# A change to a kernel

A Trainium2 kernel in raw Bass. Each change is traced through the code before it is run; then its result is given, and at the end why.

## The inputs

From the reference program:

~~~python
D_MODEL = 1024
BATCH = 1
SEQ = 256
DEPTH = 2
N_A_LAYERS = DEPTH // 2
N_B_LAYERS = DEPTH - N_A_LAYERS
MLSTM_HEADS = 4
MLSTM_INNER = 2 * D_MODEL
MLSTM_HEAD_DIM = MLSTM_INNER // MLSTM_HEADS
CONV_WIDTH = 4
MLSTM_CHUNK = 128
ATTN_HEADS = 16
ATTN_HEAD_DIM = D_MODEL // ATTN_HEADS
MOBA_BLOCK = 256
MOBA_TOPK = 3
MOBA_QCHUNK = 32
N_EXPERTS = 16
N_GROUPS = 4
EXPERTS_PER_GROUP = N_EXPERTS // N_GROUPS
MOE_TOPK = 2
D_FF_EXPERT = 512
MOE_ROW_BLOCK = 256
DEEPNORM_ALPHA = (2.0 * DEPTH) ** 0.25
DEEPNORM_BETA = (8.0 * DEPTH) ** -0.25
LN_EPS = 1e-5
N_MOD_PER_LAYER = 6
D_FF = 2816
FFN_RESID = 0.5
EPS = 1e-6
GM_WIDTH = 512
GM_GROUPS = 4
GM_GROUP_DIM = GM_WIDTH // GM_GROUPS
GM_CHUNK = 128
MLA_HEADS = 8
MLA_Q_RANK = 384
MLA_KV_RANK = 256
MLA_NOPE = 64
MLA_ROPE = 32
MLA_QK_DIM = MLA_NOPE + MLA_ROPE
MLA_V = 64
MLA_WIDTH = MLA_HEADS * MLA_V
ROPE_THETA = 10000.0
Q_BLOCK = 128
SSD_HEADS = 8
SSD_HEAD_DIM = 64
SSD_INNER = SSD_HEADS * SSD_HEAD_DIM
SSD_GROUPS = 2
def setup_inputs(seed=0):
    out = dict(first_inputs(seed))
    for name, value in second_inputs(seed + 1).items():
        if name != "x":
            out[name + "_2"] = value
    return out
def setup_inputs(seed=0):
    import zlib
    import numpy as np
    out = dict(_drawn_inputs(seed))
    spreads = {}
    factors = {'a_gn_g': 8.0,
     'a_skip': 8.0,
     'gm_v_norm_2': 7.39,
     'mla_q_norm_2': 8.0,
     'mla_kv_norm_2': 5.56,
     'mla_q_gain_2': 8.0,
     'mla_k_gain_2': 8.0,
     'ssd_conv_b_2': 3.019}
    for name, (base, spread) in spreads.items():
        noise = np.random.default_rng([zlib.crc32(name.encode()), seed]).standard_normal(out[name].shape)
        drawn = base * np.exp(spread * noise) if base else spread * noise
        out[name] = __import__('jax').numpy.asarray(drawn.astype(out[name].dtype))
    for name, factor in factors.items():
        out[name] = (out[name] * factor).astype(out[name].dtype)
    return out
~~~

## The kernel

This version passes the check below. Parts that the changes do not touch are left out, as marked.

~~~python
from contextlib import ExitStack
import numpy as np
import concourse.bass as bass
from concourse import mybir
F32 = mybir.dt.float32
F32R = mybir.dt.float32r
I32 = mybir.dt.int32
ALU = mybir.AluOpType
ACT = mybir.ActivationFunctionType
AX = mybir.AxisListType
P = 128
T = 256
TT = T // P
D = 1024
DC = D // P
DEPTH = 2
# ... lines 17 to 33 left out
FF = 2816
# ... lines 35 to 55 left out
WSLOTS = 4
# ... lines 57 to 64 left out
HB = 128
SLOTS = 64
PAIRS = NE // 2
# ... lines 68 to 71 left out
BODY = 4
STEPS = FF // HB
WBUFS = 3
# ... lines 75 to 85 left out
class Signal:
    def __init__(self, sem):
        self.sem, self.seen = sem, {}
    def upto(self, who, n=1):
        self.seen[who] = self.seen.get(who, 0) + n
        return self.seen[who]
def build(nc, A, out):
    ctx = ExitStack()
    with ctx:
        def sb(name, shape, dt=F32):
            return ctx.enter_context(nc.sbuf_tensor(name, shape, dt))
# ... lines 97 to 102 stand in the diff
            pass
        x_hi = sb("x_hi", [P, DC, T])
        with nc.sbuf_tensor("ada_parts", [P, DC * T], F32) as ada_parts:
            pass
        x_lo = sb("x_lo", [P, DC, T])
        with nc.sbuf_tensor("SQ", [P, DC, T], F32) as SQ:
# ... lines 109 to 111 left out
        ident = sb("ident", [P, P])
# ... lines 113 to 138 left out
        eps_rms = sb("eps_rms", [P, 1])
        one_c = sb("one_c", [P, 1])
        nrm = sb("nrm", [P, 2, T])
        sm = sb("sm", [P, 540])
        with nc.sbuf_tensor("arena", [P, 18904], F32) as arena:
            pass
        with ExitStack() as overlay:
            def part(name, shape):
                return overlay.enter_context(nc.sbuf_tensor(name, shape, F32))
# ... lines 148 to 151 left out
        with ExitStack() as overlay:
            wt_mix = [part(name, [P, 2, DC * P]) for name in ("wx_hi", "wx_lo")]
        with ExitStack() as overlay:
            part("before_w_in", [P, 12336])
# ... lines 156 to 163 stand in the diff
        sg = sb("sg", [P, 2, T])
        bank = [ctx.enter_context(nc.psum_tensor(f"bank{i}", [P, 512], F32)) for i in range(4)]
        yacc = [ctx.enter_context(nc.psum_tensor(f"yacc{i}", [P, 512], F32)) for i in range(4)]
        def ysum(m):
            return yacc[m // 2][:, (m % 2) * T:(m % 2 + 1) * T]
        def view(off, *shape, parts=P):
            n = int(np.prod(shape))
            v = arena[0:parts, off:off + n]
            if len(shape) == 2:
                return v.rearrange("p (a b) -> p a b", a=shape[0])
            if len(shape) == 3:
                return v.rearrange("p (a b c) -> p a b c", a=shape[0], b=shape[1])
            return v
        col = {}
        for t, rows in enumerate(TABLE):
# ... lines 179 to 182 left out
        def vec(name, i):
            t, r = col[name]
            return pcol[:, t, r + i:r + i + 1]
# ... lines 186 to 192 left out
        bank_full = [sem(f"bank_full{i}") for i in range(4)]
        bank_drained = [sem(f"bank_drained{i}") for i in range(4)]
# ... lines 195 to 198 left out
        out_landed = sem("out_landed")
# ... lines 200 to 206 left out
        x_ready = Signal(sem("x_ready"))
        sum_ready = Signal(sem("sum_ready"))
        centered = Signal(sem("centered"))
        squared = Signal(sem("squared"))
# ... lines 211 to 223 left out
        hsq_ready = Signal(sem("hsq_ready"))
        router_exp = Signal(sem("router_exp"))
# ... lines 226 to 234 stand in the diff
        y0_summed = sem("y0_summed")
        y1_summed = sem("y1_summed")
        sum_done = sem("sum_done")
        part_scattered = sem("part_scattered")
        normed = Signal(sem("normed"))
        wt_hi_ready, wt_lo_ready = sem("wt_hi_ready"), sem("wt_lo_ready")
        x_hi_ready, x_lo_ready = Signal(sem("x_hi_ready")), Signal(sem("x_lo_ready"))
# ... lines 242 to 250 left out
        down_done = Signal(sem("down_done"))
# ... lines 252 to 275 left out
        uses = {}
        freed = []
        tags = []
        def bank_of(name):
            return bank[uses[name] % 4]
        def full(name):
            k = uses[name]
            return bank_full[k % 4], k // 4 + 1
        def drained(name):
            k = uses[name]
            return bank_drained[k % 4], k // 4 + 1
# ... lines 287 to 295 left out
        def pair_drained(l, i, odd, step):
            b, n = pair_use(l, i, odd, step)
            return bank_drained[b], n + 1
        def pair_bank(l, i, odd, step):
            return bank[pair_use(l, i, odd, step)[0]]
        def pair_drain_sem(l, i, odd, step):
            return bank_drained[pair_use(l, i, odd, step)[0]]
# ... lines 303 to 309 left out
                pair(PAIRS // 2 - 1, odd)
# ... lines 311 to 321 stand in the diff
            tiles = [(f"m{l}.{tag}{m}", f"m{l}.{unit}", DC, cols, m % 4)
                     for tag, unit, cols, ms in (("cq", "cq", QR, range(3)), ("ckv", "ckv", KVR + ROPE, range(2)),
                                                 ("xbc", "xbc0", 512, range(4)), ("xbc", "xbc1", 512 + SH, range(4, 8)),
                                                 ("u", "u", GMW, range(4)), ("z", "z", SI, range(4))) for m in ms]
            split[f"mix{l}"] = first, tiles
            first += len(tiles)
            tiles = []
# ... lines 329 to 335 stand in the diff
        xin = view(512, TT, D)
# ... lines 337 to 393 left out
        Ph = [view(O2 + 3072 + 512 * i, TT, T) for i in range(2)]
# ... lines 395 to 401 stand in the diff
            mm = nc.tensor.matmul
            def fill(name):
                k = len(uses)
                uses[name] = k
                if k >= 4:
                    pe.wait_ge(bank_drained[k % 4], k // 4)
                return bank[k % 4]
            def filled(name, ins):
                ins.then_inc(bank_full[uses[name] % 4], 1)
# ... lines 411 to 427 left out
            def part_product(phase, q, hi, lo, fresh=False):
                first, tiles = split[phase]
                name, _, n, _, _ = tiles[q]
                b = fill(name)
                for i, (w, x) in enumerate(((0, hi), (1, hi), (0, lo))):
                    if i < 2:
                        pe.wait_ge((wt_hi_ready, wt_lo_ready)[i], first + q + 1)
                    w = part_tile(w, phase, q)
                    for k in range(n):
                        if fresh and i != 1:
                            ready = x_lo_ready if i else x_hi_ready
                            pe.wait_ge(ready.sem, ready.upto("pe"))
# ... lines 440 to 445 stand in the diff
                b = fill(name)
                for k in range(n):
                    if fresh is not None:
                        pe.wait_ge(fresh.sem, fresh.upto("pe"))
                    if moved is not None:
                        pe.wait_ge(*drained(f"{moved}{k}"))
                    last = mm(b[:, 0:T], ones[:, :], src[:, k, :], start=(k == 0), stop=(k == n - 1))
                filled(name, last)
# ... lines 454 to 601 left out
                head_out(h)
# ... lines 603 to 642 stand in the diff
                    down(0, j, first=(j == 0))
                with pe.Fori(1, turns) as i:
                    for j in range(BODY):
                        up(i, j + 1)
                        down(i, j)
                for j in range(rest):
# ... lines 649 to 656 stand in the diff
            def routing(l):
                b = fill(f"logits{l}")
# ... lines 659 to 883 left out
            layer_norm("ln10")
# ... lines 885 to 894 stand in the diff
                def token_major(name, i, w, src, n):
                    b = fill(name)
                    for k in range(w.shape[1]):
# ... lines 898 to 1015 left out
                for n in range(NB):
                    for hf in range(2):
                        weights(f"{t}g{n}.{hf}", wait=False)
# ... lines 1019 to 1025 left out
                    for m in range(DC):
                        part_product(f"merge{l}", q, y_hi, y_lo)
                        q += 1
                for hf in range(2):
# ... lines 1030 to 1046 stand in the diff
        def _(act):
            f = nc.scalar.activation
            def evac(name, dst, src=None, func=ACT.Copy, last=True, **kw):
                act.wait_ge(*full(name))
                ins = f(dst, bank_of(name)[0:dst.shape[0], 0:T] if src is None else src, func, **kw)
                if last:
                    ins.then_inc(drain_sem(name), 1)
            for t, rows in enumerate(TABLE):
# ... lines 1055 to 1059 left out
                if t == 0:
# ... lines 1061 to 1063 left out
                    f(cT[:, :, :], pcol[:, t_c, r_c:r_c + DC].unsqueeze(2).broadcast_to([P, DC, 32]), ACT.Silu).then_inc(c_ready, 1)
# ... lines 1065 to 1069 left out
            def conv_silu(m, dst, bias, n):
                act.wait_ge(conv_summed.sem, conv_summed.upto("act"))
                f(dst[:, m, :], dst[:, m, :], ACT.Silu, bias=vec(bias, n)).then_inc(conv_ready.sem, 1)
            def high(phase, q):
                first, tiles = split[phase]
                if q >= len(tiles):
                    return
                u = tags.index(tiles[q][1])
# ... lines 1078 to 1084 stand in the diff
                f(x_hi[:, k, :].bitcast(F32R), H[:, k, :], ACT.Copy).then_inc(x_hi_ready.sem, 1)
            for q in range(WBUFS):
                high("w_in", q)
# ... lines 1088 to 1134 left out
            f(hsq, hm, ACT.Square).then_inc(hsq_ready.sem, 1)
            evac(f"gvar{NH - 1}", nrm[:, 0, :], func=ACT.Sqrt, scale=1.0 / DH, bias=eps_ln[:, :])
            def squares(fresh, moved=None):
                for k in range(DC):
                    if moved is None:
                        act.wait_ge(fresh.sem, fresh.upto("act"))
                    else:
                        act.wait_ge(*drained(f"{moved}{k}"))
                    f(SQ[:, k, :], X[:, k, :], ACT.Square).then_inc(squared.sem, 1)
            def layer_norm(tag, outs):
                squares(centered)
                evac(f"{tag}.var", nrm[:, 0, :], func=ACT.Sqrt, scale=1.0 / D, bias=eps_ln[:, :])
                for n, (dst, ready) in enumerate(outs):
                    for k in range(DC):
# ... lines 1149 to 1157 stand in the diff
                for n in range(2 * TT):
                    i, half = divmod(n, 2)
                    evac(f"ht{l}.{n}", Htok[:, i, :, half * (P // 2):(half + 1) * (P // 2)],
                         bank_of(f"ht{l}.{n}")[:, :].rearrange("p (c k) -> p k c", k=DC))
            def moe(l):
# ... lines 1163 to 1177 left out
                with act.If(flag > 0):
                    act.wait_ge(over_filled[l], 1)
                    f(gT, bank[0][0:NE, 0:T], ACT.Copy).then_inc(over_moved[l], 1)
# ... lines 1181 to 1183 left out
                            .then_inc(over_moved[l], 1)
                    with act.Fori(0, NE) as e:
# ... lines 1186 to 1192 stand in the diff
                    act.wait_ge(w_landed[u % WSLOTS], i * 48 + 48 * (u // WSLOTS + 1))
# ... lines 1194 to 1217 stand in the diff
                    step(0, j)
                with act.Fori(1, turns) as i:
                    for j in range(BODY):
                        step(i, j)
                for j in range(rest):
                    step(turns, j, min(2, rest - 1 - j))
# ... lines 1224 to 1260 left out
            attention("moba", AH, oa, projected)
            layer_norm("ln10", [(H, h_ready)])
# ... lines 1263 to 1276 stand in the diff
                    high(f"mix{l}", m + 2)
                    evac(f"{t}cq{m}", cq[:, m, :], last=False)
# ... lines 1279 to 1358 left out
                for n in range(NB):
                    for m in range(DC):
# ... lines 1361 to 1363 left out
                        if m == 0:
# ... lines 1365 to 1371 left out
                            if n:
                                act.wait_ge(*full(f"{t}br{n - 1}.{DC - 1}"))
                            f(y_hi[:, :, :].bitcast(F32R), (yA, yB, yC)[n], ACT.Copy).then_inc(y_hi_ready.sem, 1)
                    for m in range(DC):
                        high(f"merge{l}", q + WBUFS)
                        q += 1
                        if n == NB - 1:
                            act.wait_ge(merged_ready.sem, merged_ready.upto("act"))
                            f(x_hi[:, m, :].bitcast(F32R), merged[:, m, :], ACT.Copy).then_inc(x_hi_ready.sem, 1)
# ... lines 1381 to 1391 stand in the diff
            tt, ts, stt = v.tensor_tensor, v.tensor_scalar, v.scalar_tensor_tensor
            steps = [0]
            def link(ins):
                ins.then_inc(dve_steps, 1)
                steps[0] += 1
                dve.wait_ge(dve_steps, steps[0])
            def moved(name, ins):
                ins.then_inc(drain_sem(name), 1)
            def rows(ap, n):
                return ap.unsqueeze(1).broadcast_to([ap.shape[0], n, ap.shape[1]])
# ... lines 1402 to 1412 left out
            def finish_ada(n0, n1):
# ... lines 1414 to 1418 left out
                for g in range(0, 4 * ADA_UNITS, 3 * DC):
                    first, end = max(g + DC, c0), min(g + 3 * DC, c1)
# ... lines 1421 to 1441 left out
            def low(phase, q):
                first, tiles = split[phase]
                if q < len(tiles):
                    dve.wait_ge(wt_hi_ready, first + q + 1)
                    tt(part_tile(1, phase, q).bitcast(F32R), raw_tile(phase, q), part_tile(0, phase, q),
                       ALU.subtract).then_inc(wt_lo_ready, 1)
# ... lines 1448 to 1558 left out
            def layer_norm(tag, layer, s, outs=()):
# ... lines 1560 to 1602 left out
                for m in range(DC):
                    last = ts(X[:, m, :], X[:, m, :], lnv[:, 5, m:m + 1], None, ALU.add)
# ... lines 1605 to 1617 stand in the diff
                gate, e, selp = s3(0, TT, NE), s3(32, TT, NE), s3(200, TT, NE)
                top, tot = sm[:, 192:194], sm[:, 194:196]
                dve.wait_ge(*full(f"logits{l}"))
# ... lines 1621 to 1667 left out
            def moe(l):
# ... lines 1669 to 1678 left out
                def pair(i, odd):
                    last_pair = isinstance(i, int) and 2 * i + odd == PAIRS - 1
                    if not last_pair:
                        first = isinstance(i, int) and 2 * i + odd == 0
# ... lines 1683 to 1695 left out
                    v.tensor_copy(ye[:, 0:512], pair_bank(l, i, odd, "d0")[:, :]) \
                        .then_inc(pair_drain_sem(l, i, odd, "d0"), 1)
# ... lines 1698 to 1700 left out
                with dve.If(flag > 0):
                    blocks = FE // HB
                    dve.wait_ge(over_moved[l], NE // 2 + 1)
                    with dve.Fori(0, NE) as e:
                        for n in range(blocks):
                            dve.wait_ge(over_silu[l], e * blocks + n + 1)
                            tt(sgw_o, sg_o, gbc[:, bass.ds(e, 1), :].rearrange("p a t -> p (a t)"), ALU.mult) \
                                .then_inc(over_scaled[l], 1)
# ... lines 1709 to 1715 stand in the diff
                    tt(w_lo[:, j % 2, part, :].bitcast(F32R),
# ... lines 1717 to 1730 stand in the diff
                        for part in range(2):
# ... lines 1732 to 1744 stand in the diff
                    step(0, j)
# ... lines 1746 to 1750 left out
            def attention(tag, heads, score):
# ... lines 1752 to 1754 left out
                def scores(h):
                    name, c, S = f"{tag}.s{h}", 64 + 8 * (h % 2), Ss[h % 2]
                    dve.wait_ge(*full(name))
# ... lines 1758 to 1804 left out
            layer_norm("ln10", 1, 0, [(H, *modulation(1, 1), h_ready)])
# ... lines 1806 to 1826 stand in the diff
                dve.wait_ge(pad_cleared.sem, pad_cleared.upto("dve"))
                x8, a8, u8 = sm[:, 128:144], sm[:, 144:160], sm[:, 160:176]
                dtv, da = sm[:, 416:432].rearrange("p (i h) -> p i h", i=TT), sm[:, 432:448].rearrange("p (i h) -> p i h", i=TT)
                for name, src, n, gain, r in (("cq", cq, 3, "qn", 0), ("ckv", ckv, 2, "kvn", 1)):
                    dve.wait_ge(*drained(f"{t}{name}ms"))
# ... lines 1832 to 1935 left out
                for n in range(NB):
# ... lines 1937 to 1943 left out
                    for m in range(DC):
                        name, gate = f"{t}br{n}.{m}", sig[n % 2][:, m, :]
                        dve.wait_ge(*full(name))
# ... lines 1947 to 1956 left out
                        low(f"merge{l}", q + WBUFS)
# ... lines 1958 to 1970 stand in the diff
            def slot_free(u):
                if u >= WSLOTS:
                    sp.wait_ge(*freed[u - WSLOTS])
            def load(tag, *pieces):
# ... lines 1975 to 1979 left out
                for n, (src, k) in enumerate(pieces):
                    cols = src.shape[1]
# ... lines 1982 to 1987 left out
            def swiglu(tag, sources):
                u0, d0 = nxt[0], freed[nxt[0]][1] - 1
                assert tags[u0] == f"{tag}.0"
                def step(i, j):
                    u = (u0 + j) % WSLOTS
                    wg, wu, wd = sources(i, j)
                    o = DC * HB
                    for n, src in enumerate((wg, wu)):
                        sp.dma_start(wring[:, u, n * o:(n + 1) * o].rearrange("p (k n) -> p k n", k=DC), src) \
                            .then_inc(w_landed[u], 16)
                    sp.dma_start(wring[:, u, 2 * o:2 * o + D], wd).then_inc(w_landed[u], 16)
                turns, rest = swiglu_turns(STEPS)
                for j in range(BODY):
                    slot_free(u0 + j)
                    step(0, j)
                with sp.Fori(1, turns) as i:
                    for j in range(BODY):
                        sp.wait_ge(w_lo_ready[2], i * BODY + (d0 + j + 1 - BODY))
                        step(i, j)
                for j in range(rest):
                    sp.wait_ge(w_lo_ready[2], turns * BODY + d0 + j + 1 - BODY)
                    step(turns, j)
                nxt[0] += STEPS
# ... lines 2011 to 2087 left out
            for n in range(2):
                cols = slice(n * 512, (n + 1) * 512)
# ... lines 2090 to 2093 left out
            for l in range(DEPTH):
# ... lines 2095 to 2107 left out
                    load(f"{t}br{n}", (A["w_branch_2"][l, n], 4))
                for hf in range(2):
# ... lines 2110 to 2120 stand in the diff
            n_steps = [0]
            def link(ins):
                ins.then_inc(pool_steps, 1)
                n_steps[0] += 1
                pool.wait_ge(pool_steps, n_steps[0])
# ... lines 2126 to 2148 left out
            g.affine_select(out=alibi[:, :, :], in_=alibi[:, :, :], compare_op=ALU.is_ge, fill=NEG, **r_less_c)
            g.iota(slot_no[:, :], pattern=[[1, SLOTS]], base=1, channel_multiplier=0,
# ... lines 2151 to 2156 stand in the diff
                                    part_tile(0, f"mix{l}", q), ALU.subtract).then_inc(wt_lo_ready, 1)
_INS = ['x', 'c', 'w_ada', 'b_ada', 'ln_g', 'ln_b', 'a_w_in', 'a_conv_w', 'a_conv_b', 'a_wq', 'a_wk', 'a_wv', 'a_w_if',
# ... lines 2159 to 2178 left out
~~~

## The check

Each version is built for the chip and then run in the instruction-level simulator with its race detector on. The run must end, and the outputs must be finite and agree with the reference within bounds. A version can fail by a data race, a semaphore race, a deadlock, NaN or inf, wrong values, a read of memory that it has not written, or a refusal by the build. The simulator fills memory that was never written with NaN and refuses most reads of bytes that still belong to an earlier tile.

## Change 1, to the kernel above

~~~diff
--- before.py
+++ after.py
@@ -97,6 +97,8 @@
         def sem(name):
             return ctx.enter_context(nc.semaphore(name))
         wring = sb("wring", [P, WSLOTS, WCOLS])
+        with nc.sbuf_tensor("Xt", [P, TT, D], F32) as Xt:
+            pass
         X = sb("X", [P, DC, T])
         H = sb("H", [P, DC, T])
         with nc.sbuf_tensor("H2", [P, DC, T], F32) as H2:
@@ -156,8 +158,7 @@
             wt_w_in = [part(name, [P, WBUFS, DC * P]) for name in ("wi_hi", "wi_lo")]
         w_hi = sb("w_hi", [P, 2, 3, DC * HB])
         w_lo = sb("w_lo", [P, 2, 3, DC * HB])
-        h_hi = sb("h_hi", [P, DC, T])
-        h_lo = sb("h_lo", [P, DC, T])
+        h_split = sb("h_split", [P, DC, 2, T])
         hid_hi = sb("hid_hi", [P, 2, T])
         hid_lo = sb("hid_lo", [P, 2, T])
         hid = sb("hid", [P, T])
@@ -226,9 +227,17 @@
         route_ready = Signal(sem("route_ready"))
         silu_ready = Signal(sem("silu_ready"))
         h_mix_ready = Signal(sem("h_mix_ready"))
-        h_ffn_ready = Signal(sem("h_ffn_ready"))
         h_hi_ready = Signal(sem("h_hi_ready"))
-        h_lo_ready = Signal(sem("h_lo_ready"))
+        xt_ready = sem("xt_ready")
+        squares_summed = Signal(sem("squares_summed"))
+        std_ready = Signal(sem("std_ready"))
+        rstd_ready = Signal(sem("rstd_ready"))
+        rows_scaled = Signal(sem("rows_scaled"))
+        rbc_ready = Signal(sem("rbc_ready"))
+        right_ready = sem("right_ready")
+        gate_ready = sem("gate_ready")
+        hid_split = sem("hid_split")
+        o_summed = sem("o_summed")
         w_hi_ready, w_lo_ready = ([sem(f"{name}_{part}_ready") for name in ("gate", "up", "down")]
                                   for part in ("hi", "lo"))
         hid_ready = sem("hid_ready")
@@ -311,11 +320,20 @@
         split = {}
         def raw_tile(phase, q):
             _, tag, k, cols, m = split[phase][1][q]
+            if k == 2:
+                o = m * 2 * cols
+                return wring[:, tags.index(tag) % WSLOTS, o:o + 2 * cols].rearrange("p (k n) -> p k n", k=2)
             return wring[:, tags.index(tag) % WSLOTS, 0:k * cols].rearrange("p (k n) -> p k n", k=k)[:, :, m * P:(m + 1) * P]
         def part_tile(lo, phase, q):
-            k = split[phase][1][q][2]
+            k, cols = split[phase][1][q][2:4]
+            n = cols if k == 2 else P
             w = (wt_w_in if phase == "w_in" else wt_mix if "mix" in phase else wt_merge)[lo]
-            return w[:, q % w.shape[1], 0:k * P].rearrange("p (k n) -> p k n", k=k)
+            return w[:, q % w.shape[1], 0:k * n].rearrange("p (k n) -> p k n", k=k)
+        def tile_done(phase, q):
+            name, _, k, _, m = split[phase][1][q]
+            if k == 2:
+                return o_summed, DC * int(phase[-1]) + q - (len(split[phase][1]) - DC) + 1
+            return full(name)
         split["w_in"] = 0, [(f"w_in{m}", f"a_w_in{m // 4}", DC, 512, m % 4) for m in range(2 * DIC)]
         first = 2 * DIC
         for l in range(DEPTH):
@@ -329,7 +347,7 @@
             for n in range(NB):
                 tiles += [(f"m{l}.g{n}.{m}", f"m{l}.g{n}.{m // 4}", DC, 512, m % 4) for m in range(DC)]
                 tiles += [(f"m{l}.br{n}.{m}", f"m{l}.br{n}", 4, D, m) for m in range(DC)]
-            tiles += [(f"m{l}.o{m}", f"m{l}.o{m // 4}", DC, 512, m % 4) for m in range(DC)]
+            tiles += [(f"m{l}.o{m}", f"m{l}.o{m // 4}", 2, 512, m % 4) for m in range(DC)]
             split[f"merge{l}"] = first, tiles
             first += len(tiles)
         prow = view(0, 4, P)
@@ -395,7 +413,16 @@
         CB = [view(O2 + 4096 + 512 * i, TT, T) for i in range(SG)]
         sig = [view(14400 + 2048 * i, DC, T) for i in range(2)]
         merged = view(3072, DC, T)
-        xo = view(0, TT, D)
+        right = H2[:, 0:2, :]
+        scaled = H2[:, 2:4, :]
+        squared_x = [SQ[:, 4 * i:4 * i + 4, :].rearrange("p a t -> p (a t)") for i in range(TT)]
+        x_ss, x_std, x_rstd = sm[:, 532:534], sm[:, 534:536], sm[:, 536:538]
+        row_scale = nrm[:, 0, :]
+        def x_piece(phase, n):
+            if phase == 0:
+                return full_drained[f"xt{n}"]
+            return xt_ready, 4 * (phase - 1) + n + 1
+        full_drained = {}
         block = ctx.enter_context(nc.Block())
         @block.tensor
         def _(pe):
@@ -440,6 +467,22 @@
                         last = mm(b[:, 0:T], w[:, k, :].bitcast(F32R), x[:, k, :].bitcast(F32R),
                                   start=(i + k == 0), stop=(i == 2 and k == n - 1))
                 filled(name, last)
+            def out_product(l, q, hf, m):
+                phase = f"merge{l}"
+                pe.wait_ge(wt_hi_ready, split[phase][0] + q + 1)
+                pe.wait_ge(wt_lo_ready, split[phase][0] + q + 1)
+                w_hi, w_lo = (part_tile(lo, phase, q) for lo in range(2))
+                for a in range(2):
+                    k = 2 * m + a
+                    if hf == 0:
+                        pe.wait_ge(x_hi_ready.sem, x_hi_ready.upto("pe"))
+                        pe.wait_ge(x_lo_ready.sem, x_lo_ready.upto("pe"))
+                    for i in range(TT):
+                        for n, (x, w) in enumerate(((x_hi, w_hi), (x_hi, w_lo), (x_lo, w_hi))):
+                            last = mm(yacc[2 * hf + i][:, :], x[:, k, i * P:(i + 1) * P].bitcast(F32R),
+                                      w[:, a, :].bitcast(F32R), start=(k == n == 0), stop=(k == DC - 1 and n == 2),
+                                      skip_group_check=True)
+                last.then_inc(o_summed, 1)
             def split_by(phase, q):
                 freed[-1] = wt_lo_ready, split[phase][0] + q + 1
             def column_sums(name, src, n, fresh=None, moved=None):
@@ -603,40 +646,80 @@
             def layer_norm(tag):
                 column_sums(f"{tag}.mean", X, DC, sum_ready)
                 column_sums(f"{tag}.var", SQ, DC, squared)
-            def rms_norm(tag):
-                column_sums(f"{tag}.ms", SQ, DC, squared)
+            def turn_tokens():
+                pe.wait_ge(x_ready.sem, x_ready.upto("pe", DC))
+                for n in range(4):
+                    hf, i = divmod(n, 2)
+                    b = fill(f"xt{n}")
+                    for m in range(4):
+                        last = nc.tensor.transpose(b[:, m * P:(m + 1) * P], X[:, 4 * hf + m, i * P:(i + 1) * P], ident[:, :])
+                    filled(f"xt{n}", last)
+                    full_drained[f"xt{n}"] = drained(f"xt{n}")
+            def turn_features(tag, phase):
+                for kk in range(DC // 2):
+                    if kk % 2 == 0:
+                        for i in range(TT):
+                            pe.wait_ge(*x_piece(phase, kk + i))
+                    b = fill(f"{tag}.x{kk}")
+                    for a in range(2):
+                        for i in range(TT):
+                            o = a * T + i * P
+                            k = 2 * kk + a
+                            last = nc.tensor.transpose(b[:, o:o + P], Xt[:, i, k * P:(k + 1) * P], ident[:, :])
+                    filled(f"{tag}.x{kk}", last)
+            def scale_rows():
+                pe.wait_ge(rstd_ready.sem, rstd_ready.upto("pe"))
+                for i in range(TT):
+                    last = mm(yacc[0][:, i * P:(i + 1) * P], x_rstd[:, i:i + 1].broadcast_to([P, P]), ident[:, :],
+                              start=True, stop=True)
+                last.then_inc(rows_scaled.sem, 1)
             def swiglu(tag):
                 u0, k0, d0 = len(tags), len(uses), down_done.upto("base", 0)
                 def r(ap):
                     return ap.bitcast(F32R)
                 def up(i, j, fresh=False):
-                    k = k0 + j
-                    pe.wait_ge(bank_drained[k % 4], i * (BODY // 4) + k // 4)
-                    b = bank[k % 4]
                     for g in range(2):
-                        for n, (w, x) in enumerate(((w_hi, h_hi), (w_lo, h_hi), (w_hi, h_lo))):
-                            if n < 2:
-                                pe.wait_ge((w_hi_ready, w_lo_ready)[n][g], i * BODY + (d0 + j + 1))
+                        k = k0 + 2 * j + g
+                        pe.wait_ge(bank_drained[k % 4], i * (2 * BODY // 4) + k // 4)
+                        b = bank[k % 4]
+                        pe.wait_ge(w_hi_ready[g], i * BODY + (d0 + j + 1))
+                        pe.wait_ge(w_lo_ready[g], i * BODY + (d0 + j + 1))
+                        def whole(c, start, stop):
+                            return mm(b[:, :], r(w_hi[:, j % 2, g, c * HB:(c + 1) * HB]),
+                                      r(h_split[:, c, :, :].rearrange("p a t -> p (a t)")), start=start, stop=stop,
+                                      skip_group_check=True)
+                        def left(c, start, stop):
+                            return mm(b[:, 0:T], r(w_lo[:, j % 2, g, c * HB:(c + 1) * HB]), r(h_split[:, c, 0, :]),
+                                      start=start, stop=stop, skip_group_check=True)
+                        if fresh:
                             for c in range(DC):
-                                if fresh and g == 0 and n != 1:
-                                    part = h_lo_ready if n else h_hi_ready
-                                    pe.wait_ge(part.sem, part.upto("pe"))
-                                last = mm(b[:, g * T:(g + 1) * T], r(w[:, j % 2, g, c * HB:(c + 1) * HB]), r(x[:, c, :]),
-                                          start=(n + c == 0), stop=(n == 2 and c == DC - 1))
-                    last.then_inc(bank_full[k % 4], 1)
+                                if g == 0:
+                                    pe.wait_ge(h_hi_ready.sem, h_hi_ready.upto("pe"))
+                                left(c, c == 0, False)
+                            for c in range(DC):
+                                if g == 0 and c % 2 == 0:
+                                    pe.wait_ge(*drained(f"{tag}.x{c // 2}"))
+                                last = whole(c, False, c == DC - 1)
+                        else:
+                            for c in range(DC):
+                                whole(c, c == 0, False)
+                                last = left(c, False, c == DC - 1)
+                        last.then_inc(bank_full[k % 4], 1)
                 def down(i, j, first=False, final=False):
                     for ready in (w_hi_ready, w_lo_ready):
                         pe.wait_ge(ready[2], i * BODY + (d0 + j + 1))
                     pe.wait_ge(hid_ready, i * BODY + (d0 + j + 1))
-                    for m in range(DC):
-                        if final and m and m % 2 == 0:
+                    for y in range(4):
+                        hf, t = divmod(y, 2)
+                        if final and y:
                             last.then_inc(sum_done, 1)
                         for n, (w, x) in enumerate(((w_hi, hid_hi), (w_lo, hid_hi), (w_hi, hid_lo))):
-                            last = mm(ysum(m), r(w[:, j % 2, 2, m * P:(m + 1) * P]), r(x[:, j % 2, :]),
-                                      start=first and m % 2 == 0 and n == 0, stop=final and m % 2 == 1 and n == 2,
-                                      skip_group_check=True)
+                            last = mm(yacc[y][:, :], r(x[:, j % 2, t * P:(t + 1) * P]),
+                                      r(w[:, j % 2, 2, hf * 512:(hf + 1) * 512]), start=first and n == 0,
+                                      stop=final and n == 2, skip_group_check=True)
                     last.then_inc(down_done.sem, 1)
                 up(0, 0, True)
+                scale_rows()
                 turns, rest = divmod(STEPS - 1, BODY)
                 for j in range(BODY):
                     up(0, j + 1)
@@ -649,8 +732,9 @@
                     up(turns, j + 1)
                     down(turns, j)
                 down(turns, rest, final=True)
+                for s in range(2 * STEPS):
+                    uses[f"{tag}.{s}"] = k0 + s
                 for s in range(STEPS):
-                    uses[f"{tag}.{s}"] = k0 + s
                     tags.append(f"{tag}.{s}")
                     freed.append((w_lo_ready[2], d0 + s + 1))
                 down_done.upto("base", STEPS)
@@ -885,10 +969,12 @@
             routing(1)
             moe(1)
             layer_norm("ln11")
+            turn_tokens()
             for l in range(DEPTH):
-                rms_norm(f"f1{l}")
+                turn_features(f"f1{l}", 3 * l)
                 swiglu(f"f1{l}")
-                rms_norm(f"mx{l}")
+                turn_features(f"mx{l}", 3 * l + 1)
+                scale_rows()
                 t = f"m{l}."
                 def unit(tag, k, n):
                     return weights(t + tag)[:, 0:k * n].rearrange("p (k n) -> p k n", k=k)
@@ -1030,17 +1116,10 @@
                     weights(f"{t}o{hf}", wait=False)
                     split_by(f"merge{l}", q + 3)
                     for m in range(4):
-                        part_product(f"merge{l}", q, x_hi, x_lo, hf + m == 0)
+                        out_product(l, q, hf, m)
                         q += 1
-                rms_norm(f"f2{l}")
+                turn_features(f"f2{l}", 3 * l + 2)
                 swiglu(f"f2{l}")
-            pe.wait_ge(x_ready.sem, DC * (1 + 2 * DEPTH))
-            for i in range(TT):
-                for hf in range(2):
-                    b = fill(f"out{i}.{hf}")
-                    for m in range(4):
-                        last = nc.tensor.transpose(b[:, m * P:(m + 1) * P], X[:, 4 * hf + m, i * P:(i + 1) * P], ident[:, :])
-                    filled(f"out{i}.{hf}", last)
         def swiglu_turns(steps):
             return divmod(steps, BODY)
         @block.scalar
@@ -1078,7 +1157,7 @@
                 act.wait_ge(w_landed[u % WSLOTS], 48 * (u // WSLOTS + 1))
                 bufs = 2 if "mix" in phase else WBUFS
                 if q >= bufs:
-                    act.wait_ge(*full(tiles[q - bufs][0]))
+                    act.wait_ge(*tile_done(phase, q - bufs))
                 f(part_tile(0, phase, q).bitcast(F32R), raw_tile(phase, q), ACT.Copy).then_inc(wt_hi_ready, 1)
             for k in range(DC):
                 act.wait_ge(h_ready.sem, h_ready.upto("act"))
@@ -1149,9 +1228,17 @@
                         act.wait_ge(normed.sem, normed.upto("act"))
                         offset = lnv[:, 2 * n + 1, k:k + 1] if dst is not X else vec("ln_b", (2 * DEPTH - 1) * DC + k)
                         f(dst[:, k, :], dst[:, k, :], ACT.Identity, bias=offset).then_inc(ready.sem, 1)
-            def rms_norm(tag, moved=None):
-                squares(x_ready, moved)
-                evac(f"{tag}.ms", nrm[:, 0, :], func=ACT.Sqrt, scale=1.0 / D, bias=eps_rms[:, :])
+            def token_scale(phase):
+                for i in range(TT):
+                    for hf in range(2):
+                        act.wait_ge(*x_piece(phase, 2 * hf + i))
+                    last = f(squared_x[i], Xt[:, i, :], ACT.Square, accum_out=x_ss[:, i:i + 1])
+                last.then_inc(squares_summed.sem, 1)
+                act.wait_ge(squares_summed.sem, squares_summed.upto("act"))
+                f(x_std, x_ss, ACT.Sqrt, scale=1.0 / D, bias=eps_rms[:, :]).then_inc(std_ready.sem, 1)
+            def scale_rows():
+                act.wait_ge(rows_scaled.sem, rows_scaled.upto("act"))
+                f(row_scale, yacc[0][:, 0:T], ACT.Copy).then_inc(rbc_ready.sem, 1)
             def routing(l):
                 act.wait_ge(*drained(f"logits{l}"))
                 f(sm[:, 32:64], sm[:, 32:64], ACT.Exp).then_inc(router_exp.sem, 1)
@@ -1186,7 +1273,7 @@
                         for n in range(FE // HB):
                             act.wait_ge(over_up[l], e * (FE // HB) + n + 1)
                             f(sg_o, bank[1][:, 0:T], ACT.Silu).then_inc(over_silu[l], 1)
-            def swiglu(tag, n):
+            def swiglu(tag, n, gain, l, phase):
                 k0, d0, u0 = uses[f"{tag}.0"], n * STEPS, tags.index(f"{tag}.0")
                 def high(i, j, part):
                     u = u0 + j
@@ -1194,24 +1281,33 @@
                     f(w_hi[:, j % 2, part, :].bitcast(F32R), wring[:, u % WSLOTS, part * DC * HB:(part + 1) * DC * HB],
                       ACT.Copy).then_inc(w_hi_ready[part], 1)
                 def step(i, j, ahead=2):
-                    k = k0 + j
-                    act.wait_ge(bank_full[k % 4], i + k // 4 + 1)
-                    f(sg[:, j % 2, :], bank[k % 4][:, 0:T], ACT.Silu).then_inc(silu_ready.sem, 1)
-                    if ahead == 2:
-                        for part in range(2):
-                            high(i, j + 2, part)
+                    first = isinstance(i, int) and i == j == 0
+                    for g in range(2):
+                        k = k0 + 2 * j + g
+                        act.wait_ge(bank_full[k % 4], i * (2 * BODY // 4) + k // 4 + 1)
+                        if not first:
+                            act.wait_ge(bank_drained[(k - 2) % 4], i * (2 * BODY // 4) + (k - 2) // 4 + 1)
+                        f(right[:, g, :], bank[k % 4][:, T:2 * T], ACT.Copy).then_inc(right_ready, 1)
+                        if first and g == 0:
+                            scale_rows()
+                        if ahead == 2:
+                            high(i, j + 2, g)
+                    act.wait_ge(gate_ready, i * BODY + (d0 + j + 1))
+                    f(sg[:, j % 2, :], scaled[:, 0, :], ACT.Silu).then_inc(silu_ready.sem, 1)
                     if ahead >= 1:
-                        if not (isinstance(i, int) and i == j == 0):
+                        if not first:
                             act.wait_ge(down_done.sem, i * BODY + (d0 + j))
                         high(i, j + 1, 2)
-                high(0, 0, 0)
-                for k in range(DC):
-                    act.wait_ge(h_ffn_ready.sem, h_ffn_ready.upto("act"))
-                    f(h_hi[:, k, :].bitcast(F32R), H[:, k, :], ACT.Copy).then_inc(h_hi_ready.sem, 1)
-                    if k == 3:
-                        high(0, 0, 1)
-                high(0, 1, 0)
-                high(0, 1, 1)
+                for j in range(2):
+                    for part in range(2):
+                        high(0, j, part)
+                for kk in range(DC // 2):
+                    act.wait_ge(*full(f"{tag}.x{kk}"))
+                    for a in range(2):
+                        k = 2 * kk + a
+                        f(h_split[:, k, 0, :].bitcast(F32R), bank_of(f"{tag}.x{kk}")[:, a * T:(a + 1) * T], ACT.Copy,
+                          scale=vec(gain, l * DC + k)).then_inc(h_hi_ready.sem, 1)
+                token_scale(phase)
                 high(0, 0, 2)
                 turns, rest = swiglu_turns(STEPS)
                 for j in range(BODY):
@@ -1263,14 +1359,21 @@
             routing(1)
             moe(1)
             layer_norm("ln11", [(X, x_ready)])
+            act.wait_ge(*full("xt3"))
+            for n in range(4):
+                hf, i = divmod(n, 2)
+                evac(f"xt{n}", Xt[:, i, hf * 512:(hf + 1) * 512], bank_of(f"xt{n}")[:, :])
             for l in range(DEPTH):
-                rms_norm(f"f1{l}")
-                swiglu(f"f1{l}", 2 * l)
-                rms_norm(f"mx{l}")
+                swiglu(f"f1{l}", 2 * l, "ffn1", l, 3 * l)
                 t = f"m{l}."
                 high(f"mix{l}", 0)
+                token_scale(3 * l + 1)
+                scale_rows()
                 for k in range(DC):
-                    act.wait_ge(h_mix_ready.sem, h_mix_ready.upto("act"))
+                    if k % 2 == 0:
+                        act.wait_ge(h_mix_ready.sem, h_mix_ready.upto("act"))
+                    else:
+                        act.wait_ge(*drained(f"mx{l}.x{k // 2}"))
                     f(x_hi[:, k, :].bitcast(F32R), H[:, k, :], ACT.Copy).then_inc(x_hi_ready.sem, 1)
                 high(f"mix{l}", 1)
                 for m in range(3):
@@ -1381,11 +1484,7 @@
                 for m in range(DC):
                     high(f"merge{l}", q + WBUFS)
                     q += 1
-                rms_norm(f"f2{l}", f"{t}o")
-                swiglu(f"f2{l}", 2 * l + 1)
-            for i in range(TT):
-                for hf in range(2):
-                    evac(f"out{i}.{hf}", xo[:, i, hf * 512:(hf + 1) * 512], bank_of(f"out{i}.{hf}")[:, :])
+                swiglu(f"f2{l}", 2 * l + 1, "ffn2", l, 3 * l + 2)
         @block.vector
         def _(dve):
             v = nc.vector
@@ -1605,13 +1704,9 @@
                 link(last)
             def modulation(layer, s):
                 return (layer * 2 + s) * 3 * DC, ((layer * 2 + s) * 3 + 1) * DC
-            def rms_norm(tag, gain, l, ready):
-                dve.wait_ge(*drained(f"{tag}.ms"))
-                link(v.reciprocal(nrm[:, 0, :], nrm[:, 0, :]))
-                for k in range(DC):
-                    stt(H[:, k, :], X[:, k, :], vec(gain, l * DC + k), nrm[:, 0, :], ALU.mult, ALU.mult) \
-                        .then_inc(ready.sem, 1)
-                dve.wait_ge(ready.sem, ready.upto("dve", DC))
+            def token_rstd():
+                dve.wait_ge(std_ready.sem, std_ready.upto("dve"))
+                v.reciprocal(x_rstd, x_std).then_inc(rstd_ready.sem, 1)
             def routing(l):
                 def s3(a, n, m):
                     return sm[:, a:a + n * m].rearrange("p (n m) -> p n m", n=n)
@@ -1709,7 +1804,7 @@
                             dve.wait_ge(over_scaled[l], e * blocks + n + 1)
                             tt(hid_o, sgw_o, bank[1][:, T:2 * T], ALU.mult).then_inc(over_hid[l], 1)
                     dve.wait_ge(over_down[l], NE * blocks)
-            def swiglu(tag, n):
+            def swiglu(tag, n, gain, l, ahead):
                 k0, d0, u0 = uses[f"{tag}.0"], n * STEPS, tags.index(f"{tag}.0")
                 def low(i, j, part):
                     dve.wait_ge(w_hi_ready[part], i * BODY + (d0 + j + 1))
@@ -1717,14 +1812,24 @@
                        wring[:, (u0 + j) % WSLOTS, part * DC * HB:(part + 1) * DC * HB], w_hi[:, j % 2, part, :],
                        ALU.subtract).then_inc(w_lo_ready[part], 1)
                 def step(i, j, ahead=2):
-                    k = k0 + j
+                    first = isinstance(i, int) and i == j == 0
+                    for g in range(2):
+                        k = k0 + 2 * j + g
+                        dve.wait_ge(right_ready, i * (2 * BODY) + (2 * (d0 + j) + g + 1))
+                        tt(scaled[:, g, :], bank[k % 4][:, 0:T], right[:, g, :], ALU.add).then_inc(bank_drained[k % 4], 1)
+                    for g in range(2):
+                        k = k0 + 2 * j + g
+                        dve.wait_ge(bank_drained[k % 4], i * (2 * BODY // 4) + k // 4 + 1)
+                    if first:
+                        dve.wait_ge(rbc_ready.sem, rbc_ready.upto("dve"))
+                    tt(scaled, scaled, rows(row_scale, 2), ALU.mult).then_inc(gate_ready, 1)
+                    dve.wait_ge(gate_ready, i * BODY + (d0 + j + 1))
                     dve.wait_ge(silu_ready.sem, i * BODY + (d0 + j + 1))
-                    if not (isinstance(i, int) and i == j == 0):
+                    if not first:
                         dve.wait_ge(hid_ready, i * BODY + (d0 + j))
-                    up = bank[k % 4][:, T:2 * T]
-                    tt(hid[:, :], sg[:, j % 2, :], up, ALU.mult)
-                    tt(hid_hi[:, j % 2, :].bitcast(F32R), sg[:, j % 2, :], up, ALU.mult).then_inc(bank_drained[k % 4], 1)
-                    dve.wait_ge(bank_drained[k % 4], i + k // 4 + 1)
+                    tt(hid[:, :], sg[:, j % 2, :], scaled[:, 1, :], ALU.mult)
+                    tt(hid_hi[:, j % 2, :].bitcast(F32R), sg[:, j % 2, :], scaled[:, 1, :], ALU.mult).then_inc(hid_split, 1)
+                    dve.wait_ge(hid_split, i * BODY + (d0 + j + 1))
                     tt(hid_lo[:, j % 2, :].bitcast(F32R), hid[:, :], hid_hi[:, j % 2, :], ALU.subtract) \
                         .then_inc(hid_ready, 1)
                     if ahead == 2:
@@ -1732,13 +1837,19 @@
                             low(i, j + 2, part)
                     if ahead >= 1:
                         low(i, j + 1, 2)
-                low(0, 0, 0)
-                for k in range(DC):
-                    dve.wait_ge(h_hi_ready.sem, h_hi_ready.upto("dve"))
-                    tt(h_lo[:, k, :].bitcast(F32R), H[:, k, :], h_hi[:, k, :], ALU.subtract).then_inc(h_lo_ready.sem, 1)
-                low(0, 0, 1)
-                low(0, 1, 0)
-                low(0, 1, 1)
+                if ahead:
+                    for j in range(2):
+                        for part in range(2):
+                            low(0, j, part)
+                    return
+                for kk in range(DC // 2):
+                    dve.wait_ge(h_hi_ready.sem, h_hi_ready.upto("dve", 2))
+                    for a in range(2):
+                        k = 2 * kk + a
+                        last = stt(h_split[:, k, 1, :].bitcast(F32R), bank_of(f"{tag}.x{kk}")[:, a * T:(a + 1) * T],
+                                   vec(gain, l * DC + k), h_split[:, k, 0, :], ALU.mult, ALU.subtract)
+                    moved(f"{tag}.x{kk}", last)
+                token_rstd()
                 low(0, 0, 2)
                 turns, rest = swiglu_turns(STEPS)
                 for j in range(BODY):
@@ -1806,21 +1917,41 @@
             routing(1)
             moe(1)
             layer_norm("ln11", 1, 1)
-            done = [0]
-            def half_step(tag):
-                swiglu(tag, done[0] // STEPS)
-                done[0] += STEPS
-                for m in range(DC):
-                    if m < DC - 2:
-                        dve.wait_ge(sum_done, (done[0] // STEPS - 1) * (DC // 2 - 1) + m // 2 + 1)
+            halves = [(f"f{i + 1}{l}", 2 * l + i, f"ffn{i + 1}", l) for l in range(DEPTH) for i in range(2)]
+            def ffn_weights(n):
+                swiglu(*halves[n], True)
+            def half_step(n):
+                swiglu(*halves[n], False)
+                if n % 2 and n + 1 < len(halves):
+                    ffn_weights(n + 1)
+                for y in range(4):
+                    hf, i = divmod(y, 2)
+                    if y < 3:
+                        dve.wait_ge(sum_done, 3 * n + y + 1)
                     else:
-                        dve.wait_ge(down_done.sem, done[0])
-                    stt(X[:, m, :], ysum(m), 0.5, X[:, m, :], ALU.mult, ALU.add).then_inc(x_ready.sem, 1)
+                        dve.wait_ge(down_done.sem, (n + 1) * STEPS)
+                    x = Xt[:, i, hf * 512:(hf + 1) * 512]
+                    stt(x, yacc[y][:, :], 0.5, x, ALU.mult, ALU.add).then_inc(xt_ready, 1)
+            ffn_weights(0)
             for l in range(DEPTH):
-                rms_norm(f"f1{l}", "ffn1", l, h_ffn_ready)
-                half_step(f"f1{l}")
-                rms_norm(f"mx{l}", "mix", l, h_mix_ready)
+                half_step(2 * l)
+                token_rstd()
+                dve.wait_ge(rbc_ready.sem, rbc_ready.upto("dve"))
                 for k in range(DC):
+                    kk, a = divmod(k, 2)
+                    name = f"mx{l}.x{kk}"
+                    dve.wait_ge(*full(name))
+                    last = stt(H[:, k, :], bank_of(name)[:, a * T:(a + 1) * T], vec("mix", l * DC + k), row_scale,
+                               ALU.mult, ALU.mult)
+                    if a:
+                        moved(name, last)
+                    else:
+                        last.then_inc(h_mix_ready.sem, 1)
+                for k in range(DC):
+                    if k % 2 == 0:
+                        dve.wait_ge(h_mix_ready.sem, h_mix_ready.upto("dve"))
+                    else:
+                        dve.wait_ge(*drained(f"mx{l}.x{k // 2}"))
                     x_low(H, k)
                 t = f"m{l}."
                 v.memset(xb[:, :, 0:PAD], 0.0).then_inc(pad_cleared.sem, 1)
@@ -1958,13 +2089,18 @@
                         q += 1
                         if n == NB - 1:
                             x_low(merged, m)
-                for m in range(DC):
-                    dve.wait_ge(*full(f"{t}o{m}"))
-                    moved(f"{t}o{m}", tt(X[:, m, :], bank_of(f"{t}o{m}")[:, 0:T], X[:, m, :], ALU.add))
+                def add_out(hf):
+                    for i in range(TT):
+                        dve.wait_ge(o_summed, DC * l + 4 * (hf + 1))
+                        x = Xt[:, i, hf * 512:(hf + 1) * 512]
+                        tt(x, yacc[2 * hf + i][:, :], x, ALU.add).then_inc(xt_ready, 1)
+                for m in range(DC - WBUFS):
                     low(f"merge{l}", q + WBUFS)
                     q += 1
-                rms_norm(f"f2{l}", "ffn2", l, h_ffn_ready)
-                half_step(f"f2{l}")
+                add_out(0)
+                ffn_weights(2 * l + 1)
+                add_out(1)
+                half_step(2 * l + 1)
         @block.sync
         def _(sp):
             nxt = [0]
@@ -2110,11 +2246,12 @@
                     load(f"{t}o{hf}", (A["w_out_2"][l][:, hf * 512:(hf + 1) * 512], DC))
                 swiglu(f"f2{l}", ffn(A["ffn2_w_in_2"][l], A["ffn2_w_out_2"][l]))
             assert nxt[0] == len(tags)
-            for i in range(TT):
-                for hf in range(2):
-                    sp.wait_ge(*drained(f"out{i}.{hf}"))
-            sp.dma_start(out[0].rearrange("(i p) d -> p i d", p=P), xo).then_inc(out_landed, 16)
-            sp.wait_ge(out_landed, 16)
+            for n in range(4):
+                hf, i = divmod(n, 2)
+                sp.wait_ge(*x_piece(3 * DEPTH, n))
+                sp.dma_start(out[0][i * P:(i + 1) * P, hf * 512:(hf + 1) * 512], Xt[:, i, hf * 512:(hf + 1) * 512]) \
+                    .then_inc(out_landed, 16)
+            sp.wait_ge(out_landed, 4 * 16)
         @block.gpsimd
         def _(pool):
             g = nc.gpsimd
@@ -2151,6 +2288,7 @@
                    allow_small_or_imprecise_dtypes=True).then_inc(consts_made, 1)
             for l in range(DEPTH):
                 first, tiles = split[f"mix{l}"]
+                pool.wait_ge(down_done.sem, (2 * l + 1) * STEPS - 1)
                 for q in range(len(tiles)):
                     pool.wait_ge(wt_hi_ready, first + q + 1)
                     g.tensor_tensor(part_tile(1, f"mix{l}", q).bitcast(F32R), raw_tile(f"mix{l}", q),
~~~

### Trace

1. Hunks in order.
 - `Xt` takes 8 KiB and is released before `X`, so `Xt` and `X` share bytes. `h_split` replaces `h_hi` and `h_lo` (same bytes).
 - New semaphores: `xt_ready`, `right_ready`, `gate_ready`, `hid_split`, `o_summed` and others.
 - `raw_tile`, `part_tile` and `tile_done` get a `k == 2` form for the `o` tiles.
 - `right` and `scaled` sit in `H2`, the squares in `SQ`, the statistics in `sm[:, 532:538]`, the row scale in `nrm[:, 0, :]`.
 - PE: `out_product` into `yacc`, `turn_tokens`, `turn_features`, `scale_rows`; `up` uses two banks per step; `down` is token-major.
 - ACT: `token_scale`, `scale_rows`, a reordered `swiglu`; the `rms_norm` before f2 is gone.
 - DVE: `ffn_weights`, a new `half_step`, `add_out`.
 - SP: four output DMAs. Pool: a wait on `down_done`.

2. `Xt` over `X`: can ACT overwrite `X` before PE has read it? `act.wait_ge(*full("xt3"))` precedes all four evacuations. The four transposes fill four different banks and matmuls complete in program order, so `xt3` full means that every read of `X` is done.

3. `x_piece` counts. Each half step and each pair of `add_out` calls adds 4 to `xt_ready`: 6 phases, 24 in all. The last output waits for 4*(6-1)+3+1 = 24. `turn_features` at kk = 0 waits for pieces 0 and 1 (columns 0 to 511), at kk = 2 for pieces 2 and 3. The numbering y = 2*hf + i agrees in every writer.

4. `up` banks. Step j uses k = k0+2j+g, and 8 uses per turn give 2 per bank, matching `i * (2 * BODY // 4)`. In the fresh step, `left(0)` with start clears the whole bank's bits; `whole(0)` then adds on the left half and overwrites the right half, which is the wanted sum. Elsewhere `whole(0)` starts and `left` adds. The bank of `x0` is reused by up(0,0), which waits for its drain by DVE, and DVE waits for both ACT reads (`upto("dve", 2)`). No collision is left there.

5. Steps of ACT and DVE. For j = 0, `right_ready` reaches 2*d0+1 and 2*d0+2; DVE adds bank and `right` (one PSUM input), drains, waits for both drains, multiplies and raises `gate_ready`. At j = 1 ACT waits for the drain of use k-2 before rewriting `right`. A middle trip, i = 2, j = 0: (k0-2+g)//4 + 4 + 1, which is the previous step's use. The tail has STEPS = 22, so rest = 2 and ahead is 1, then 0. `scaled` is rewritten only after `silu_ready` of the step before.

6. `scale_rows`. The stationary operand is rstd per token, the moving one the identity, so each partition receives rstd per column. ACT copies it out of `yacc[0]`; down(0,0) cannot write there first, because `hid_ready` follows DVE's wait on `rbc_ready`. PE reaches it after up(0,0), which needs nothing from the row scale, so no cycle forms.

7. `out_product`: m = 0..3 with a = 0, 1 covers k = 0..7, and `raw_tile` at m*1024 takes rows 2m and 2m+1 of the unit. x_hi and x_lo are waited for eight times at hf = 0. `o_summed` is 4 at the end of hf 0 and 8 at the end of hf 1. The arithmetic is right.

8. What shares bytes with the ffn weights? `arena` is released at once, and the `overlay` parts are released too, so `w_hi` begins at the arena's first float. `w_hi` has 2*3*1024 = 6144 floats: 0 to 6144. `w_lo` is 6144 to 12288, `h_split` 12288 to 16384. `wt_mix` is 0 to 4096.
 The Pool wait fits this: `wx_lo` slot 0 (2048 to 3072) is `w_hi[:, 0, 2]`, read by down 20, and `(2l+1)*STEPS-1` downs cover it. Slot 1 is `w_hi[:, 1, 0]`, read by up 21, which PE issues before down 20. That reuse is ordered.

9. The same question for `wt_merge`. Its place is declared in lines 148 to 151, left out, but the printed lines bound it. It has hi and lo parts of WBUFS*1024 = 3072 floats each. While it is used, `merged` holds 3072 to 5120 and `sig` holds 14400 to 18496. Inside the arena, below `sig`, this leaves 0 to 3072 and 5120 to 14400.
 The early ffn writes cover `w_hi` 0 to 2048 and 3072 to 5120, and `w_lo` 6144 to 8192 and 9216 to 11264. The only untouched run of 3072 floats below `sig` is 11264 to 14400, which holds one of the two parts. So hi or lo must overlap a written range, if both lie in the arena as `wt_w_in` and `wt_mix` do.

10. Are those writes ordered after PE's last reads of `wt_merge`? For l = 0, ACT's last merge tile is o7: `act.wait_ge(*tile_done(phase, q - bufs))` waits for o4, `o_summed` >= 5. Next in ACT's queue comes `swiglu(f"f2{l}", ...)`, whose first lines are `high(0, j, part)` for j = 0, 1. Those wait only for `w_landed`.
 DVE runs the five remaining `low` calls, `add_out(0)` (waits for `o_summed` 4) and `ffn_weights(1)`, whose `low` waits only for `w_hi_ready[part]`. Tiles o5, o6 and o7 take all three slots of `wt_merge`, hi and lo, and their completion is waited for only in `add_out(1)`, after the writes.
 The loads do not help: the ring slots are freed by `wt_lo_ready`, raised by DVE and not by PE. The removed `rms_norm(f"f2{l}", f"{t}o")` carried the wait for every drained `o` tile before the first `high`. Nothing replaces it.

11. Timing of that pair. After o4, ACT does one copy for o7 and then four ffn copies. PE has three tiles of 12 matmuls with 512 columns each. The third ffn copy and DVE's `low(0, 1, 0)` into 9216 to 10240 can well fall while o6 or o7 is read. The Trainium skill's overview says engines run in parallel and synchronise only through semaphores, so PE's queue order gives ACT and DVE nothing.

12. Remaining places. `sum_done` gets 3 per swiglu, matching `3 * n + y + 1`. `hid_hi` reuse is covered by `down_done` through `w_hi_ready[2]`. For f2 to the next f1, `w_hi` parts 0 and 1 were last read by ups 20 and 21, seen by ACT through `bank_full`. `h_mix_ready` now has four increments and its printed waits match; hidden waiters cannot be checked.

13. Weighing. Numbers, banks and waits of the new arithmetic hold. The one fault is the early write of f2's split weights over merge tiles that PE is still reading, with no semaphore between. It rests on the hidden placement of `wt_merge`, which the live ranges of `merged` and `sig` nearly force. The forecast is a data race in the first layer's transition from the out projection to f2.

Verdict before the run: it fails with a data race (chance of passing: 27 in 100).

### Result

The version read memory that it had not written, or went out of bounds.

~~~text
RuntimeError: Attempt to read data for sbuf tensor wm_hi (id: 53) accessed memory that's potentially conflicting with
  - w_lo (line 96, 
~~~

## Trying a fix

Step 10 found this fault. The message, cut after its first conflicting tensor, names `wm_hi` (id 53), read where `w_lo` (line 96) has claimed bytes. A wait for the layer's last `o_summed` before ACT's first `high` also holds back DVE's `low`, through `w_hi_ready`.

~~~diff
--- before.py
+++ after.py
@@ -1485,4 +1485,5 @@
                     high(f"merge{l}", q + WBUFS)
                     q += 1
+                act.wait_ge(o_summed, DC * (l + 1))
                 swiglu(f"f2{l}", 2 * l + 1, "ffn2", l, 3 * l + 2)
         @block.vector
~~~

`out_product` raises `o_summed` eight times a layer, so `DC * (l + 1)` covers o5, o6 and o7. DVE's four `low` calls follow ACT's copies, so both writers are ordered. No cycle forms: the last merge copies and subtractions precede the new wait and `ffn_weights`, and PE needs nothing later for these tiles. The main risk is a second fault in left-out placements or waits that this read hid. Chance of passing: 82 in 100.

The patched version passed the check.

The run confirms that ordering the early f2 writes after the layer's last `o_summed` removes the refused read; the patched version was not run on a chip. The patch cures the fault but may add more order than needed: it gives up the overlap of ACT's four early copies and DVE's four `low` calls with o5 to o7. The wait could stand later, before the first write that overlaps `wt_merge`, whose placement is left out.

## Why change 1 failed

The rule, from the code: bytes shared by two tensors need the last read ordered before the new write. Before the change the drained `o` tiles gave that order, since each drain followed PE's full signal for the tile. A chip could be harmed too: engines synchronise only through semaphores, by the Trainium skill's overview, and PE could multiply by ffn weights (not run).

The trace in hindsight. Steps 9 to 11 reached the cause. The message names `w_lo`, which only DVE's `low` writes, and DVE has issued its own reads of the merge tiles before them, so the refused read is PE's. Which `low` call landed on `wm_hi` is not shown, since the placement is left out; step 11 named `low(0, 1, 0)` only as a candidate. Step 13 chose the wrong report: "The forecast is a data race". It assumed the overlap would be met as two unordered accesses. The check as printed also refuses most reads of bytes that still belong to an earlier tile. Once an ffn write has landed, PE's later read of the merge tile meets that refusal; step 11 saw the write landing during PE's remaining tiles and did not ask which detector speaks first.

Step 9 requires at least one overlapping range, not all, so step 10 did not show that each early copy and each early `low` does harm. The patched version orders all of them, and its run does not tell them apart. The count of three unfinished tiles (o5, o6, o7) holds.

To carry over. When weight preparation for the next phase is moved ahead of a wait, check each early write against the last read of the tensor that shares its bytes. If the write can land first, the simulator may refuse the stale read, as here, rather than report a race.
